# A change to a kernel

A Trainium2 kernel in Tile for eight cores. Each change is traced through the code before it is run; then its result is given, and at the end why.

## The inputs

From the reference program:

~~~python
D_MODEL = 1024
BATCH = 1
SEQ = 256
DEPTH = 2
CHUNK = 128
N_SGU_GROUPS = 8
SGU_WIDTH = D_MODEL
SGU_GROUP = SGU_WIDTH // N_SGU_GROUPS
DIFF_HEAD_DIM = 64
N_DIFF_HEADS = D_MODEL // (2 * DIFF_HEAD_DIM)
DIFF_QK_WIDTH = N_DIFF_HEADS * 2 * DIFF_HEAD_DIM
DIFF_V_WIDTH = N_DIFF_HEADS * 2 * DIFF_HEAD_DIM
Q_BLOCK = 128
ROPE_THETA = 10000.0
N_BRANCH = 2
IN_WIDTH = 2 * SGU_WIDTH + 2 * DIFF_QK_WIDTH + DIFF_V_WIDTH + N_BRANCH * D_MODEL
SPLITS = [SGU_WIDTH, 2 * SGU_WIDTH, 2 * SGU_WIDTH + DIFF_QK_WIDTH,
          2 * SGU_WIDTH + 2 * DIFF_QK_WIDTH,
          2 * SGU_WIDTH + 2 * DIFF_QK_WIDTH + DIFF_V_WIDTH]
D_FF = 2816
ALPHA = (2.0 * DEPTH) ** 0.25
BETA = (8.0 * DEPTH) ** -0.25
LN_EPS = 1e-5
kernel_name = "hybrid_sgu_diffattn_macaron_deepnorm"
_drawn_inputs = setup_float32
def setup_float32(seed: int = 0) -> dict:
    key = jax.random.key(0)
    ks = jax.random.split(key, 20)
    f32 = jnp.float32
    nrm = lambda k, shape, s: jax.random.normal(k, shape, f32) * s
    x = jax.random.normal(ks[0], (BATCH, SEQ, D_MODEL), f32)
    w_in = nrm(ks[1], (DEPTH, D_MODEL, IN_WIDTH), D_MODEL ** -0.5)
    gate_b = nrm(ks[2], (DEPTH, N_BRANCH, D_MODEL), 0.02)
    sgu_ln_g = 1.0 + nrm(ks[3], (DEPTH, SGU_WIDTH), 0.02)
    sgu_ln_b = nrm(ks[4], (DEPTH, SGU_WIDTH), 0.02)
    sgu_w = nrm(ks[5], (DEPTH, N_SGU_GROUPS, CHUNK, CHUNK), CHUNK ** -0.5)
    sgu_b = 1.0 + nrm(ks[6], (DEPTH, N_SGU_GROUPS, CHUNK), 0.02)
    lam = nrm(ks[7], (DEPTH, 4, DIFF_HEAD_DIM), 0.1)
    diff_ln_g = 1.0 + nrm(ks[8], (DEPTH, 2 * DIFF_HEAD_DIM), 0.02)
    w_branch = jnp.concatenate([
        nrm(ks[9], (DEPTH, 1, SGU_WIDTH, D_MODEL), BETA * SGU_WIDTH ** -0.5),
        nrm(ks[10], (DEPTH, 1, DIFF_V_WIDTH, D_MODEL), BETA * DIFF_V_WIDTH ** -0.5)], axis=1)
    w_out = nrm(ks[11], (DEPTH, D_MODEL, D_MODEL), BETA * D_MODEL ** -0.5)
    ffn_w1 = nrm(ks[12], (DEPTH, 2, D_MODEL, D_FF), D_MODEL ** -0.5)
    ffn_w3 = nrm(ks[13], (DEPTH, 2, D_MODEL, D_FF), D_MODEL ** -0.5)
    ffn_w2 = nrm(ks[14], (DEPTH, 2, D_FF, D_MODEL), BETA * D_FF ** -0.5)
    ln_g = 1.0 + nrm(ks[15], (DEPTH, 3, D_MODEL), 0.02)
    ln_b = nrm(ks[16], (DEPTH, 3, D_MODEL), 0.02)
    return {"x": x, "w_in": w_in, "gate_b": gate_b, "sgu_ln_g": sgu_ln_g,
            "sgu_ln_b": sgu_ln_b, "sgu_w": sgu_w, "sgu_b": sgu_b, "lam": lam,
            "diff_ln_g": diff_ln_g, "w_branch": w_branch, "w_out": w_out,
            "ffn_w1": ffn_w1, "ffn_w3": ffn_w3, "ffn_w2": ffn_w2,
            "ln_g": ln_g, "ln_b": ln_b}
def setup_float32(seed=0):
    import zlib
    import numpy as np
    out = dict(_drawn_inputs(seed))
    spreads = {}
    factors = {'gate_b': 8.0,
     'sgu_ln_g': 161.768,
     'sgu_ln_b': 161.522,
     'sgu_b': 96.049,
     'lam': 3.78,
     'diff_ln_g': 33.259}
    for name, (base, spread) in spreads.items():
        noise = np.random.default_rng([zlib.crc32(name.encode()), seed]).standard_normal(out[name].shape)
        drawn = base * np.exp(spread * noise) if base else spread * noise
        out[name] = __import__('jax').numpy.asarray(drawn.astype(out[name].dtype))
    for name, factor in factors.items():
        out[name] = (out[name] * factor).astype(out[name].dtype)
    return out
def setup_inputs():
    return {k: jnp.asarray(v).astype(jnp.bfloat16) for k, v in setup_float32(0).items()}
~~~

## The kernel

This version passes the check below. Lines that stand in the diff are not repeated here, as marked.

~~~python
import math
import numpy as np
import ml_dtypes
from contextlib import ExitStack
from concourse import mybir, bass
import concourse.tile as tile
BF = mybir.dt.bfloat16
F32 = mybir.dt.float32
I32 = mybir.dt.int32
C8 = ("core_a", "core_b", "hbm")
AF = mybir.ActivationFunctionType
OP = mybir.AluOpType
AX = mybir.AxisListType.X
# ... lines 14 to 19 stand in the diff
        "ffn_w3": (None, None, None, C8),
        "ffn_w2": (None, None, C8, None),
        "w_branch": (None, None, None, C8),
        "w_out": (None, C8, None),
        "sgu_w": (None, C8, None, None),
        "sgu_b": (None, C8, None),
        "sgu_ln_g": (None, C8),
        "sgu_ln_b": (None, C8),
        "gate_b": (None, None, C8),
    }
def lam_init(l):
    return 0.8 - 0.6 * math.exp(-0.3 * l)
def kernel(tc, ins, outs):
    nc = tc.nc
    bf = ml_dtypes.bfloat16
    with ExitStack() as es:
        pool = es.enter_context(tc.sbuf_pool(name="sb", bufs=1))
        work = es.enter_context(tc.sbuf_pool(name="wk", bufs=1))
        work2 = es.enter_context(tc.sbuf_pool(name="wk2", bufs=2))
        pmm = es.enter_context(tc.psum_pool(name="pmm", bufs=3))
        pdn = es.enter_context(tc.psum_pool(name="pdn", bufs=2))
        psm = es.enter_context(tc.psum_pool(name="psm", bufs=3))
        es.enter_context(tc.manual_schedule())
        pid = nc.sync.partition_id()
        pidv = nc.vector.partition_id()
        def PS(p, dt=F32):
            return p.tile([128, 512 if dt == F32 else 1024], dt, name="bank")
        ident_np = np.eye(128, dtype=np.float32).astype(bf)
        tril_np = np.tril(np.ones((128, 128), np.float32)).astype(bf)
        neg_np = np.where(np.tril(np.ones((128, 128))) > 0, 0.0, -1e30).astype(np.float32).astype(bf)
        rotT = np.zeros((128, 128), np.float32)
        for m in range(2):
            for d in range(32):
                rotT[m * 64 + d + 32, m * 64 + d] = -1.0
                rotT[m * 64 + d, m * 64 + d + 32] = 1.0
        pos = np.arange(256, dtype=np.float32)
        inv = 10000.0 ** (-np.arange(0, 64, 2, dtype=np.float32) / 64)
# ... lines 57 to 72 stand in the diff
            return i
        idt = pool.tile([128, 128], BF, name="idt")
        nc.scalar.dma_start(out=idt[:], in_=nc.inline_tensor(ident_np, name="idn")[:, :])
# ... lines 76 to 86 stand in the diff
            W3[l, j] = pool.tile([128, 8, 352], BF, name=f"w3_{l}{j}")
            for W, nm in ((W1, "ffn_w1"), (W3, "ffn_w3")):
                n = 8 // parts
                for i in range(parts):
                    dma(W[l, j][:, i * n:(i + 1) * n], ins[nm][l, j].rearrange("(k p) n -> p k n", p=128)[:, i * n:(i + 1) * n])
            W2[l, j] = pool.tile([128, 3, 1024], BF, name=f"w2_{l}{j}")
            dma(W2[l, j][:, 0:2, :], ins["ffn_w2"][l, j, 0:256].rearrange("(c p) n -> p c n", p=128))
            dma(W2[l, j][0:96, 2, :], ins["ffn_w2"][l, j, 256:352])
        def load_mix(l):
            for g in (1, 2, 3, 0, 4, 5, 6):
                WIN[l, g] = pool.tile([128, 8, 128], BF, name=f"win{l}{g}")
                dma(WIN[l, g][:], ins["w_in"][l].rearrange("(k p) n -> p k n", p=128)[:, :, bass.ds(pid * 128 + g * 1024, 128)])
            for b in range(2):
                WB[l, b] = pool.tile([128, 8, 128], BF, name=f"wb{l}{b}")
                dma(WB[l, b][:], ins["w_branch"][l, b].rearrange("(k p) n -> p k n", p=128))
# ... lines 102 to 108 stand in the diff
        load_ffn(1, 1)
        ones = pool.tile([128, 128], BF, name="ones")
# ... lines 111 to 118 stand in the diff
        A8 = "R p S f -> S p R f"
        Rx = [pool.tile([128, 8, 128], BF, name=f"Rx{h}") for h in range(2)]
        HAg = [pool.tile([128, 8, 128], BF, name=f"HA{h}") for h in range(2)]
        HBg = [pool.tile([128, 8, 128], BF, name=f"HB{h}") for h in range(2)]
        STg = [pool.tile([128, 8, 2], F32, name=f"STg{h}") for h in range(2)]
        V = {}
        for h in range(2):
            tp = PS(pmm, BF)
            for k in range(8):
                nc.tensor.transpose(tp[:, k * 128:(k + 1) * 128], xt[h][:, k * 128:(k + 1) * 128], ident)
            tpv = tp[:].rearrange("p (k t) -> p t k", k=8)
# ... lines 130 to 167 stand in the diff
            ls = pool.tile([128, 2, 2], F32, name="ls")
            nc.vector.reduce_sum(out=ls[:], in_=lp[:], axis=AX)
            le = pool.tile([128, 2, 2], F32, name="le")
            nc.scalar.activation(out=le[:], in_=ls[:], func=AF.Exp)
            nlam = pool.tile([128, 2], F32, name="nlam")
            for l in range(2):
                nc.vector.scalar_tensor_tensor(out=nlam[:, l:l + 1], in0=le[:, l, 1:2], scalar=-lam_init(l), in1=le[:, l, 0:1], op0=OP.add, op1=OP.subtract)
            wsm = pool.tile([128, 2, 128], BF, name="wsm")
            WST = pool.tile([128, 2, 128], BF, name="WST")
            EE = pool.tile([128, 2, 128], F32, name="EE")
            rsr = pool.tile([1, 2, 128], BF, name="rsr")
            nc.vector.tensor_tensor(out=wsm[:], in0=wsr[:], in1=tril.unsqueeze(1).to_broadcast([128, 2, 128]), op=OP.mult)
            tp = PS(psm, BF)
            for l in range(2):
                nc.tensor.transpose(tp[:, l * 128:(l + 1) * 128], wsm[:, l], ident)
            nc.vector.tensor_copy(out=WST[:].rearrange("p l t -> p (l t)"), in_=tp[:, 0:256])
            tp = PS(psm)
            nc.tensor.matmul(tp[0:1, 0:256], one1[:, 0:1], WST[:].rearrange("p l t -> p (l t)"), start=True, stop=True)
            nc.vector.tensor_copy(out=rsr[:].rearrange("p l t -> p (l t)"), in_=tp[0:1, 0:256])
            for l in range(2):
                tp = PS(psm)
                nc.tensor.matmul(tp[:, 0:128], brow[:, 0, l, :], rsr[:, l, :], start=True, stop=False)
                nc.tensor.matmul(tp[:, 0:128], one1[0:1, :], brow[:, 1, l, :], start=False, stop=True)
                nc.vector.tensor_copy(out=EE[:, l, :], in_=tp[:, 0:128])
            V.update(hgb=hgb, dgc=dgc, sgc=sgc, nlam=nlam, WST=WST, EE=EE)
        shared = [t[:] for t in XT + Rx + HAg + HBg + STg]
        cc = es.enter_context(tc.collective(replica_groups=[list(range(8))], shared_outs=shared, sems=40))
        nsem = [0]
        v = nc.vector
        H8 = "R (a b) f -> S (R a) b f"
        def xch(dst, src, pat):
            kw = {"rearrange": pat} if pat == A8 else {"repeat": pat}
            s = cc.sems[nsem[0]]
# ... lines 201 to 215 stand in the diff
            for r in range(8):
                nc.tensor.matmul(S[:, 0:128], ident, Rx[h][:, r, :], start=(r == 0), stop=(r == 7))
            y = work.tile([128, 8, 16], F32, name=f"ly{h}")
            v.scalar_tensor_tensor(out=y[:].rearrange("p k t -> p (k t)"), in0=xo[h][:].rearrange("p k t -> p (k t)"), scalar=c, in1=S[:, 0:128], op0=OP.mult, op1=OP.add)
            yb = work.tile([128, 8, 2, 16], BF, name=f"yb{h}")
# ... lines 221 to 244 stand in the diff
                xch(XT[h][:].rearrange("p (r t) k -> p r (t k)", r=8), xs[:].rearrange("p t k -> p (t k)"), R8)
                nc.gpsimd.tensor_tensor(out=xo[h][:], in0=z[:], in1=V["bcol"](l, j), op=OP.add)
            else:
                tp = PS(psm, BF)
                nc.tensor.transpose(tp[:, 0:128], xs[:].rearrange("p t k -> p (t k)"), ident)
                xf = work.tile([128, 128], BF, name=f"xf{h}")
                nc.scalar.copy(out=xf[:], in_=tp[:, 0:128])
                xch(HAg[h][:], xf[:], R8)
                nc.sync.dma_start(out=outs[0][0, h * 128:(h + 1) * 128, :].rearrange("(r t) (k p) -> (t k) r p", t=16, p=128), in_=HAg[h][:])
        def send(h, dn):
            snd = work.tile([128, 8, 8, 16], BF, name=f"snd{h}")
            for eng, i, k0, k1 in ((nc.scalar.copy, 0, 0, 4), (v.tensor_copy, 1, 0, 2), (nc.scalar.copy, 1, 2, 4)):
                eng(out=snd[:, :, i * 4 + k0:i * 4 + k1, :],
# ... lines 258 to 264 stand in the diff
            for W, O in ((W1, P1), (W3, P3)):
                for k in range(8):
                    nc.tensor.matmul(O, W[l, j][:, k, c0:c0 + cw], XT[h][:, :, k], start=(k == 0), stop=(k == 7))
# ... lines 268 to 277 stand in the diff
                cw = CT[ct][1]
                for kk in range(4):
                    k = i * 4 + kk
                    nc.tensor.matmul(dn[i][:, kk * 128:(kk + 1) * 128], W2[l, j][0:cw, ct, k * 128:(k + 1) * 128], live["h", h, ct][0:cw],
                                     start=(ct == 0 and kk == 0), stop=(ct == 2 and kk == 3), skip_group_check=True)
# ... lines 283 to 307 stand in the diff
            nc.scalar.activation(out=dmy[:, 4:5], in_=dmy[:, 0:1], func=f)
        def proj(out, l, g, h):
            for k in range(8):
                nc.tensor.matmul(out, WIN[l, g][:, k, :], XT[h][:, :, k], start=(k == 0), stop=(k == 7))
# ... lines 312 to 318 stand in the diff
            P = PS(pmm)
            projT(P[:, 0:128], l, 1, h)
            vg = work.tile([128, 128], F32, name=f"vg{h}")
            st = work.tile([128, 2], F32, name=f"vst{h}")
            nc.scalar.activation(out=vg[:], in_=P[:, 0:128], func=AF.Gelu, accum_out=st[:, 0:1])
            junk = work2.tile([128, 128], BF, name="junk")
            nc.scalar.activation(out=junk[:], in_=vg[:], func=AF.Square, accum_out=st[:, 1:2])
            xch(STg[h][:], st[:], R8)
            M["vg", h] = vg
        def m_u(l, h):
            P = PS(pmm)
            proj(P[:, 0:128], l, 0, h)
            gu = work.tile([128, 128], F32, name=f"gu{h}")
            nc.scalar.activation(out=gu[:], in_=P[:, 0:128], func=AF.Gelu)
            M["gu", h] = gu
        def m_qk(l, h):
            P = PS(pmm)
# ... lines 336 to 343 stand in the diff
            nc.scalar.copy(out=Vt[:, h, :], in_=P[:, 0:128])
        def m_gate(l, h):
            P = PS(pmm)
            for b in range(2):
                proj(P[:, b * 128:(b + 1) * 128], l, 5 + b, h)
            for b in range(2):
                tg = work.tile([128, 128], F32, name=f"tg{h}{b}")
                nc.scalar.activation(out=tg[:], in_=P[:, b * 128:(b + 1) * 128], func=AF.Tanh, scale=0.5, bias=V["hgb"][:, l * 2 + b:l * 2 + b + 1])
                M["tg", h, b] = tg
        def m_rope(l, h):
# ... lines 354 to 398 stand in the diff
            aa = M["aa", h]
            tp = PS(psm, BF)
            for i in range(h + 1):
                nc.tensor.transpose(tp[:, i * 128:(i + 1) * 128], aa[:, i * 128:(i + 1) * 128], ident)
            aT = work.tile([128, nk], BF, name=f"aT{h}")
            v.tensor_copy(out=aT[:], in_=tp[:, 0:nk])
            O = PS(psm)
            for i in range(h + 1):
                nc.tensor.matmul(O[:, 0:128], aT[:, i * 128:(i + 1) * 128], Vt[:, i, :], start=(i == 0), stop=(i == h))
            ss = work.tile([128, 1], F32, name=f"ss{h}")
            junk = work2.tile([128, 128], BF, name="junk")
            nc.scalar.activation(out=junk[:], in_=O[:, 0:128], func=AF.Square, accum_out=ss[:])
# ... lines 411 to 419 stand in the diff
        def m_hb(l, h):
            tp = PS(psm, BF)
            nc.tensor.transpose(tp[:, 0:128], M["on", h][:], ident)
            hb = work.tile([128, 128], BF, name=f"hb{h}")
            v.tensor_scalar(out=hb[:], in0=tp[:, 0:128], scalar1=V["dgc"][:, l:l + 1], scalar2=None, op0=OP.mult)
            xch(HBg[h][:], hb[:], R8)
# ... lines 426 to 439 stand in the diff
            nc.tensor.matmul(P[:, 0:128], M["vn", h][:], V["WST"][:, l, :], start=True, stop=True)
            sg = work.tile([128, 128], F32, name=f"sgt{h}")
            v.scalar_tensor_tensor(out=sg[:], in0=P[:, 0:128], scalar=V["sgc"][:, l:l + 1], in1=V["EE"][:, l, :], op0=OP.mult, op1=OP.add)
            ha = work.tile([128, 128], BF, name=f"ha{h}")
            v.tensor_tensor(out=ha[:], in0=sg[:], in1=M["gu", h][:], op=OP.mult)
            xch(HAg[h][:], ha[:], R8)
        def m_br(l, h):
            P = PS(pmm)
            for b, H in ((0, HAg), (1, HBg)):
                for r in range(8):
                    nc.tensor.matmul(P[:, b * 128:(b + 1) * 128], WB[l, b][:, r, :], H[h][:, r, :], start=(r == 0), stop=(r == 7))
            M["br", h] = P
        def m_out(l, h):
            P = M["br", h]
            m0 = work.tile([128, 128], F32, name=f"m0{h}")
            m1 = work.tile([128, 128], F32, name=f"m1{h}")
            mb = work.tile([128, 128], BF, name=f"mb{h}")
            v.scalar_tensor_tensor(out=m0[:], in0=M["tg", h, 0][:], scalar=1.0, in1=P[:, 0:128], op0=OP.add, op1=OP.mult)
            v.scalar_tensor_tensor(out=m1[:], in0=M["tg", h, 1][:], scalar=1.0, in1=P[:, 128:256], op0=OP.add, op1=OP.mult)
            v.tensor_tensor(out=mb[:], in0=m0[:], in1=m1[:], op=OP.add)
            dn = [PS(pdn), PS(pdn)]
            for k in range(8):
# ... lines 462 to 471 stand in the diff
            m_gate(l, 0)
            m_score(l, 0)
            m_sgu(l, 0)
            m_v(l, 1)
            m_u(l, 1)
# ... lines 477 to 483 stand in the diff
            m_av(l, 0)
            m_score(l, 1)
            m_rms(l, 0)
            m_exp(l, 1)
            m_hb(l, 0)
            m_sgu(l, 1)
            m_gate(l, 1)
            m_ha(l, 1)
            m_norm(l, 1)
            m_av(l, 1)
            m_rms(l, 1)
            m_br(l, 0)
            m_hb(l, 1)
            m_out(l, 0)
            m_br(l, 1)
            m_out(l, 1)
# ... lines 500 to 506 stand in the diff
            pend = mixer(l, pend)
            pend = ffn(l, 1, pend, last=(l == 1))
        pend[0]()
        pend[1]()
~~~

## The check

Each version is built for the chip and then run in the instruction-level simulator with its race detector on. The run must end, and the outputs must be finite and agree with the reference within bounds. A version can fail by a data race, a semaphore race, a deadlock, NaN or inf, wrong values, a read of memory that it has not written, or a refusal by the build. The simulator fills memory that was never written with NaN and refuses most reads of bytes that still belong to an earlier tile. Tile gives a tile its slot at its first write; tiles of one tag take their slots in the order in which the code first writes them, while other ready work may be reordered; a deadlock over slots is found when the kernel is built. The race detector takes semaphore waits and drains, with what follows from them, as order. Queue order serves between TensorE's matmuls and transposes, except in the row-tile case below; on another engine it does not order a compute instruction's write after an earlier compute instruction's read, whatever the distance. It also counts as data races, when nothing orders them, two engines on one PSUM bank and 32-partition quadrant, reads included; two matmuls from different row tiles of one tiling mode into one bank and quadrant; and two Pool instructions in which different Q7 cores both read or both write the same 16 partitions, the cores being counted from each operand's start partition. A wait on an engine's compute instruction covers its earlier compute instructions. Most reads of SBUF or PSUM bytes last written under another tensor's name are refused, padding included.

## Change 1, to the kernel above

~~~diff
--- before.py
+++ after.py
@@ -14,6 +14,7 @@
 ALPHA = 4.0 ** 0.25
 EPS = 1e-5
 MAGIC = 0x5F3759DF
+RC0, RC1, RC2 = 1.87660740, -1.25211844, 0.375511243
 def input_shard_spec():
     return {
         "ffn_w1": (None, None, None, C8),
@@ -57,16 +58,20 @@
         ang = pos[None, :] * inv[:, None].astype(np.float32)
         cos = np.tile(np.cos(ang), (4, 1))
         sin = np.tile(np.sin(ang), (4, 1))
-        cn = np.concatenate([ident_np.astype(np.float32), tril_np.astype(np.float32), rotT,
+        cos = np.concatenate([cos * 0.125, cos], axis=1)
+        sin = np.concatenate([sin * 0.125, sin], axis=1)
+        cn = np.concatenate([tril_np.astype(np.float32), rotT,
                              cos, sin, neg_np.astype(np.float32)], axis=1).astype(bf)
-        cst = pool.tile([128, 1024], BF, name="cst")
+        cst = pool.tile([128, 1408], BF, name="cst")
         xt = [pool.tile([128, 1024], BF, name=f"xin{h}") for h in range(2)]
         prev = []
+        depth = [4]
         def dma(out, in_, paced=True):
             i = nc.sync.dma_start(out=out, in_=in_)
             if paced:
-                if len(prev) >= 3:
-                    tc.add_manual_dep(i.ins, prev[-3].ins.name,
+                n = depth[0]
+                if len(prev) >= n:
+                    tc.add_manual_dep(i.ins, prev[-n].ins.name,
                                       mybir.DependencyInfo(mybir.DependencyClass.Sync, mybir.DependencyReason.DATA),
                                       reason="pace")
                 prev.append(i)
@@ -76,11 +81,11 @@
         for h in range(2):
             nc.scalar.dma_start(out=xt[h][:], in_=ins["x"][0, h * 128:(h + 1) * 128, :])
         ident = idt[:]
-        tril = cst[:, 128:256]
-        rot = cst[:, 256:384]
-        cosT = cst[:, 384:640]
-        sinT = cst[:, 640:896]
-        neg = cst[:, 896:1024]
+        tril = cst[:, 0:128]
+        rot = cst[:, 128:256]
+        cosT = cst[:, 256:768].rearrange("p (a t) -> p a t", a=2)
+        sinT = cst[:, 768:1280].rearrange("p (a t) -> p a t", a=2)
+        neg = cst[:, 1280:1408]
         W1, W3, W2, WIN, WB, WO = {}, {}, {}, {}, {}, {}
         def load_ffn(l, j, parts=2):
             W1[l, j] = pool.tile([128, 8, 352], BF, name=f"w1_{l}{j}")
@@ -102,7 +107,24 @@
             WO[l] = pool.tile([128, 1024], BF, name=f"wo{l}")
             dma(WO[l][:], ins["w_out"][l])
         load_ffn(0, 0, 2)
+        rows = pool.tile([128, 128], BF, name="rows")
+        nc.vector.memset(rows[:], 0.0)
+        q = nc.sync
+        q.dma_start(out=cst[:], in_=nc.inline_tensor(cn, name="cn")[:, :])
+        q.dma_start(out=rows[0:48, :], in_=ins["ln_g"].ap().rearrange("l j (k p) -> (l j k) p", p=128))
+        q.dma_start(out=rows[48:96, :], in_=ins["ln_b"].ap().rearrange("l j (k p) -> (l j k) p", p=128))
+        q.dma_start(out=rows[96:100, :], in_=ins["gate_b"].ap().rearrange("l j p -> (l j) p"))
+        q.dma_start(out=rows[100:102, :], in_=ins["diff_ln_g"][:, :])
+        q.dma_start(out=rows[102:104, :], in_=ins["sgu_ln_g"][:, :])
+        wsr = pool.tile([128, 2, 128], BF, name="wsr")
+        q.dma_start(out=wsr[:], in_=ins["sgu_w"].ap().rearrange("l o t r -> t (l o) r"))
+        brow = pool.tile([1, 2, 2, 128], BF, name="brow")
+        q.dma_start(out=brow[:, 0], in_=ins["sgu_ln_b"][:, :].unsqueeze(0))
+        q.dma_start(out=brow[:, 1], in_=ins["sgu_b"].ap().rearrange("l o t -> o l t"))
+        lamt = pool.tile([128, 2, 4, 64], BF, name="lamt")
+        q.dma_start(out=lamt[:], in_=ins["lam"][:, :, :].partition_broadcast(128))
         load_mix(0)
+        depth[0] = 2
         load_ffn(0, 1)
         load_ffn(1, 0)
         load_mix(1)
@@ -111,8 +133,6 @@
         nc.vector.memset(ones[:], 1.0 / 1024)
         one1 = pool.tile([128, 128], BF, name="one1")
         nc.vector.memset(one1[:], 1.0)
-        qz = pool.tile([128, 2, 2, 128], BF, name="qz")
-        nc.vector.memset(qz[:], 0.0)
         XT = [pool.tile([128, 128, 8], BF, name=f"XT{h}") for h in range(2)]
         xo = [pool.tile([128, 8, 16], F32, name=f"xo{h}") for h in range(2)]
         R8 = "R p f -> S p R f"
@@ -130,38 +150,22 @@
             nc.vector.tensor_copy(out=XT[h][:, 0:64], in_=tpv[:, 0:64])
             nc.scalar.copy(out=XT[h][:, 64:128], in_=tpv[:, 64:128])
             nc.vector.tensor_copy(out=xo[h][:].rearrange("p k t -> p t k").unsqueeze(1), in_=XT[h][:].rearrange("p (r t) k -> p r t k", r=8)[:, bass.ds(pidv, 1)])
-        rows = pool.tile([128, 128], BF, name="rows")
-        nc.vector.memset(rows[:], 0.0)
-        q = nc.scalar
-        q.dma_start(out=cst[:], in_=nc.inline_tensor(cn, name="cn")[:, :])
-        q.dma_start(out=rows[0:48, :], in_=ins["ln_g"].ap().rearrange("l j (k p) -> (l j k) p", p=128))
-        q.dma_start(out=rows[48:96, :], in_=ins["ln_b"].ap().rearrange("l j (k p) -> (l j k) p", p=128))
-        q.dma_start(out=rows[96:100, :], in_=ins["gate_b"].ap().rearrange("l j p -> (l j) p"))
-        q.dma_start(out=rows[100:102, :], in_=ins["diff_ln_g"][:, :])
-        q.dma_start(out=rows[102:104, :], in_=ins["sgu_ln_g"][:, :])
-        wsr = pool.tile([128, 2, 128], BF, name="wsr")
-        q.dma_start(out=wsr[:], in_=ins["sgu_w"].ap().rearrange("l o t r -> t (l o) r"))
-        brow = pool.tile([1, 2, 2, 128], BF, name="brow")
-        q.dma_start(out=brow[:, 0], in_=ins["sgu_ln_b"][:, :].unsqueeze(0))
-        q.dma_start(out=brow[:, 1], in_=ins["sgu_b"].ap().rearrange("l o t -> o l t"))
-        lamt = pool.tile([128, 2, 4, 64], BF, name="lamt")
-        q.dma_start(out=lamt[:], in_=ins["lam"][:, :, :].partition_broadcast(128))
         def derived_emit():
             cols = pool.tile([128, 128], F32, name="cols")
             tp = PS(psm, BF)
             nc.tensor.transpose(tp[:, 0:128], rows[:], ident)
             nc.vector.tensor_copy(out=cols[:], in_=tp[:, 0:128])
-            V["gcol"] = lambda l, j: g16[:, (l * 3 + j) * 8:(l * 3 + j) * 8 + 8].unsqueeze(2).to_broadcast([128, 8, 16])
+            V["gcol"] = lambda l, j: gs[:, (l * 3 + j) * 8:(l * 3 + j) * 8 + 8].unsqueeze(2).to_broadcast([128, 8, 16])
             V["bcol"] = lambda l, j: cols[:, 48 + (l * 3 + j) * 8:48 + (l * 3 + j) * 8 + 8].unsqueeze(2).to_broadcast([128, 8, 16])
             hgb = pool.tile([128, 4], F32, name="hgb")
             nc.vector.tensor_scalar(out=hgb[:], in0=cols[:, 96:100], scalar1=0.5, scalar2=None, op0=OP.mult)
             dgc = pool.tile([128, 2], F32, name="dgc")
             for l in range(2):
-                nc.vector.tensor_scalar(out=dgc[:, l:l + 1], in0=cols[:, 100 + l:101 + l], scalar1=(1.0 - lam_init(l)) / 16, scalar2=None, op0=OP.mult)
-            g16 = pool.tile([128, 48], F32, name="g16")
-            nc.vector.tensor_scalar(out=g16[:], in0=cols[:, 0:48], scalar1=1.0 / 16, scalar2=None, op0=OP.mult)
+                nc.vector.tensor_scalar(out=dgc[:, l:l + 1], in0=cols[:, 100 + l:101 + l], scalar1=(1.0 - lam_init(l)) * 128.0 ** 0.5, scalar2=None, op0=OP.mult)
+            gs = pool.tile([128, 48], F32, name="gs")
+            nc.vector.tensor_scalar(out=gs[:], in0=cols[:, 0:48], scalar1=RC2, scalar2=None, op0=OP.mult)
             sgc = pool.tile([128, 2], F32, name="sgc")
-            nc.vector.tensor_scalar(out=sgc[:], in0=cols[:, 102:104], scalar1=1.0 / 16, scalar2=None, op0=OP.mult)
+            nc.vector.tensor_scalar(out=sgc[:], in0=cols[:, 102:104], scalar1=1024.0, scalar2=None, op0=OP.mult)
             lp = pool.tile([128, 2, 2, 64], F32, name="lp")
             lv = lamt[:].rearrange("p l (a b) d -> p l a b d", b=2)
             nc.vector.tensor_tensor(out=lp[:], in0=lv[:, :, :, 0, :], in1=lv[:, :, :, 1, :], op=OP.mult)
@@ -201,15 +205,6 @@
             nsem[0] += 1
             inc = cc.remote_dma_broadcast_einops(dst, src, remote_sem=s, **kw)
             cc.wait_inc(s, inc, acquire=[dst])
-        def rsqrt16(x, shape, tag):
-            y = work.tile(shape, F32, name="y" + tag)
-            t = work.tile(shape, F32, name="t" + tag)
-            v.tensor_scalar(out=y[:].bitcast(I32), in0=x.bitcast(I32), scalar1=-0.5, scalar2=float(MAGIC), op0=OP.mult, op1=OP.add)
-            for c in (-3.0, -12.0):
-                v.tensor_tensor(out=t[:], in0=y[:], in1=y[:], op=OP.mult)
-                v.tensor_tensor(out=t[:], in0=t[:], in1=x, op=OP.mult)
-                v.scalar_tensor_tensor(out=y[:], in0=t[:], scalar=c, in1=y[:], op0=OP.add, op1=OP.mult)
-            return y
         live = {}
         def red1(h, c):
             S = PS(psm)
@@ -221,24 +216,34 @@
             nc.scalar.square(out=yb[:, :, 1], in_=y[:])
             v.tensor_copy(out=yb[:, :, 0], in_=y[:])
             live[h] = (y, yb)
-        def red2(h, l, j, eps, last=False):
+        def red2(h, l, j, eps, last=False, fill=()):
             y, yb = live[h]
+            fill = list(fill)
             bc = lambda a: a.unsqueeze(1).to_broadcast([128, 8, 16])
             st = PS(psm)
             for k in range(8):
                 nc.tensor.matmul(st[:, 0:32], ones[:], yb[:, k].rearrange("p a t -> p (a t)"), start=(k == 0), stop=(k == 7))
-            mu = work.tile([128, 32], F32, name=f"mu{h}")
-            v.tensor_copy(out=mu[:], in_=st[:, 0:32])
-            yg = work.tile([128, 8, 16], F32, name=f"yg{h}")
-            nc.gpsimd.tensor_tensor(out=yg[:], in0=y[:], in1=bc(mu[:, 0:16]), op=OP.subtract)
-            nc.gpsimd.tensor_tensor(out=yg[:], in0=yg[:], in1=V["gcol"](l, j), op=OP.mult)
-            m2 = work.tile([128, 16], F32, name=f"m2{h}")
-            v.tensor_tensor(out=m2[:], in0=mu[:, 0:16], in1=mu[:, 0:16], op=OP.mult)
-            va = work.tile([128, 16], F32, name=f"va{h}")
-            v.scalar_tensor_tensor(out=va[:], in0=mu[:, 16:32], scalar=eps, in1=m2[:], op0=OP.add, op1=OP.subtract)
-            rs = rsqrt16(va[:], [128, 16], f"ln{h}")
-            z = work.tile([128, 8, 16], F32, name=f"z{h}")
-            v.tensor_tensor(out=z[:], in0=yg[:], in1=bc(rs[:]), op=OP.mult)
+            w = lambda n, sh=(128, 16): work.tile(list(sh), F32, name=f"{n}{h}")
+            m2, va, y0, t, q2 = w("m2"), w("va"), w("y0"), w("t"), w("q2")
+            yc, yg, z = w("yc", (128, 8, 16)), w("yg", (128, 8, 16)), w("z", (128, 8, 16))
+            mu = w("mu")
+            v.tensor_copy(out=mu[:], in_=st[:, 0:16])
+            v.tensor_tensor(out=yc[:], in0=y[:], in1=bc(st[:, 0:16]), op=OP.subtract)
+            v.tensor_tensor(out=m2[:], in0=mu[:], in1=mu[:], op=OP.mult)
+            nc.gpsimd.tensor_tensor(out=yg[:], in0=yc[:], in1=V["gcol"](l, j), op=OP.mult)
+            v.scalar_tensor_tensor(out=va[:], in0=st[:, 16:32], scalar=eps, in1=m2[:], op0=OP.add, op1=OP.subtract)
+            if fill:
+                fill.pop(0)()
+            v.tensor_scalar(out=y0[:].bitcast(I32), in0=va[:].bitcast(I32), scalar1=-0.5, scalar2=float(MAGIC), op0=OP.mult, op1=OP.add)
+            nc.gpsimd.tensor_tensor(out=yg[:], in0=yg[:], in1=bc(y0[:]), op=OP.mult)
+            v.tensor_tensor(out=t[:], in0=y0[:], in1=y0[:], op=OP.mult)
+            if fill:
+                fill.pop(0)()
+            v.tensor_tensor(out=t[:], in0=t[:], in1=va[:], op=OP.mult)
+            v.scalar_tensor_tensor(out=q2[:], in0=t[:], scalar=RC1 / RC2, in1=t[:], op0=OP.add, op1=OP.mult)
+            for f in fill:
+                f()
+            v.scalar_tensor_tensor(out=z[:], in0=bc(q2[:]), scalar=RC0 / RC2, in1=yg[:], op0=OP.add, op1=OP.mult)
             xs = work.tile([128, 16, 8], BF, name=f"xs{h}")
             v.tensor_tensor(out=xs[:].rearrange("p t k -> p k t"), in0=z[:], in1=V["bcol"](l, j), op=OP.add)
             if not last:
@@ -258,7 +263,7 @@
                     in_=dn[i][:].rearrange("p (k r t) -> p r k t", k=4, r=8)[:, :, k0:k1, :])
             xch(Rx[h][:], snd[:].rearrange("p r k t -> p r (k t)"), A8)
         CT = [(0, 128), (128, 128), (256, 96)]
-        def up(l, j, h, ct):
+        def up_mm(l, j, h, ct):
             c0, cw = CT[ct]
             P = PS(pmm)
             P1, P3 = P[0:cw, 0:128], P[0:cw, 128:256]
@@ -268,10 +273,13 @@
             t = work2.tile([128, 128], F32, name=f"ft{ct}")
             nc.scalar.activation(out=t[0:cw], in_=P1, func=AF.Tanh, scale=0.5)
             a = work2.tile([128, 128], F32, name=f"fa{ct}")
-            v.scalar_tensor_tensor(out=a[0:cw], in0=t[0:cw], scalar=1.0, in1=P1, op0=OP.add, op1=OP.mult)
             hh = work2.tile([128, 128], BF, name=f"fh{ct}")
-            v.tensor_tensor(out=hh[0:cw], in0=a[0:cw], in1=P3, op=OP.mult)
             live["h", h, ct] = hh
+            return [lambda: v.scalar_tensor_tensor(out=a[0:cw], in0=t[0:cw], scalar=1.0, in1=P1, op0=OP.add, op1=OP.mult),
+                    lambda: v.tensor_tensor(out=hh[0:cw], in0=a[0:cw], in1=P3, op=OP.mult)]
+        def up(l, j, h, ct):
+            for f in up_mm(l, j, h, ct):
+                f()
         def down(l, j, h):
             dn = [PS(pdn), PS(pdn)]
             for i, ct in ((0, 0), (0, 1), (1, 0), (1, 1), (0, 2), (1, 2)):
@@ -283,25 +291,26 @@
             send(h, dn)
         def ffn(l, j, pend, last=False):
             jj, c, eps = (0 if j == 0 else 2), 4 * ALPHA, 16 * EPS
-            up(l, j, 0, 0)
             if pend:
                 pend[0]()
-            up(l, j, 0, 1)
-            if pend:
-                pend[1]()
+                f = up_mm(l, j, 0, 0)
+                pend[1](f)
+                up(l, j, 0, 1)
             else:
+                up(l, j, 0, 0)
+                up(l, j, 0, 1)
                 derived_emit()
             up(l, j, 0, 2)
             down(l, j, 0)
             up(l, j, 1, 0)
             up(l, j, 1, 1)
             red1(0, c)
-            up(l, j, 1, 2)
-            red2(0, l, jj, eps, last)
+            f = up_mm(l, j, 1, 2)
+            red2(0, l, jj, eps, last, f)
             if j == 0:
                 dummy(AF.Gelu)
             down(l, j, 1)
-            return [lambda: red1(1, c), lambda: red2(1, l, jj, eps, last)]
+            return [lambda: red1(1, c), lambda f=(): red2(1, l, jj, eps, last, f)]
         dmy = pool.tile([1, 8], F32, name="dmy")
         v.memset(dmy[:], 0.0)
         def dummy(f):
@@ -312,7 +321,9 @@
         def projT(out, l, g, h):
             for k in range(8):
                 nc.tensor.matmul(out, XT[h][:, :, k], WIN[l, g][:, k, :], start=(k == 0), stop=(k == 7))
-        kT = pool.tile([128, 256], BF, name="kT")
+        QK = pool.tile([128, 2, 2, 128], BF, name="QK")
+        mhalf = pool.tile([128, 1], F32, name="mhalf")
+        nc.gpsimd.memset(mhalf[:], -0.5)
         Vt = pool.tile([128, 2, 128], BF, name="Vt")
         M = {}
         def m_v(l, h):
@@ -336,8 +347,8 @@
             proj(P[:, 0:128], l, 2, h)
             proj(P[:, 128:256], l, 3, h)
             qk = work.tile([128, 256], BF, name=f"qk{h}")
-            v.tensor_copy(out=qk[:], in_=P[:, 0:256])
             M["qk", h] = qk
+            return [lambda: v.tensor_copy(out=qk[:], in_=P[:, 0:256])]
         def m_val(l, h):
             P = PS(pmm)
             projT(P[:, 0:128], l, 4, h)
@@ -354,45 +365,43 @@
             qk = M["qk", h]
             Rp = PS(psm)
             nc.tensor.matmul(Rp[:, 0:256], rot, qk[:], start=True, stop=True)
-            cs = cosT[:, h * 128:(h + 1) * 128].unsqueeze(1).to_broadcast([128, 2, 128])
-            sn = sinT[:, h * 128:(h + 1) * 128].unsqueeze(1).to_broadcast([128, 2, 128])
+            cs = cosT[:, :, h * 128:(h + 1) * 128]
+            sn = sinT[:, :, h * 128:(h + 1) * 128]
             r1 = work.tile([128, 2, 128], F32, name=f"r1{h}")
             r2 = work.tile([128, 2, 128], F32, name=f"r2{h}")
             nc.gpsimd.tensor_tensor(out=r1[:], in0=qk[:].rearrange("p (a t) -> p a t", a=2), in1=cs, op=OP.mult)
             v.tensor_tensor(out=r2[:], in0=Rp[:, 0:256].rearrange("p (a t) -> p a t", a=2), in1=sn, op=OP.mult)
-            v.tensor_tensor(out=kT[:, h * 128:(h + 1) * 128], in0=r1[:, 1], in1=r2[:, 1], op=OP.add)
-            for m in range(2):
-                sl = slice(m * 64, (m + 1) * 64)
-                v.tensor_tensor(out=qz[sl, h, m, :], in0=r1[sl, 0], in1=r2[sl, 0], op=OP.add)
+            v.tensor_tensor(out=QK[:, h], in0=r1[:], in1=r2[:], op=OP.add)
         def m_score(l, h):
             nk = (h + 1) * 128
             S = PS(pmm)
             for m in range(2):
-                nc.tensor.matmul(S[:, m * nk:(m + 1) * nk], qz[:, h, m, :], kT[:, 0:nk], start=(m == 0), stop=False, skip_group_check=True)
+                sl = slice(m * 64, (m + 1) * 64)
+                for i in range(h + 1):
+                    nc.tensor.matmul(S[:, m * nk + i * 128:m * nk + (i + 1) * 128], QK[sl, h, 0, :], QK[sl, i, 1, :], start=(m == 0 and i == 0), stop=False, skip_group_check=True)
             for m in range(2):
                 nc.tensor.matmul(S[:, (m + 1) * nk - 128:(m + 1) * nk], ident, neg, start=False, stop=(m == 1), skip_group_check=True)
             mx = work.tile([128, 2], F32, name=f"mx{h}")
-            v.reduce_max(out=mx[:], in_=S[:, 0:2 * nk].rearrange("p (m k) -> p m k", m=2), axis=AX)
-            v.tensor_scalar(out=mx[:], in0=mx[:], scalar1=-0.125, scalar2=None, op0=OP.mult)
+            v.reduce_max(out=mx[:], in_=S[:, 0:2 * nk].rearrange("p (m k) -> p m k", m=2), axis=AX, negate=True)
             M["S", h] = (S, mx)
         def m_exp(l, h):
             nk = (h + 1) * 128
             S, mx = M["S", h]
             p = work.tile([128, 2, nk], F32, name=f"p{h}")
             se = work.tile([128, 2], F32, name=f"se{h}")
-            for m in (1, 0):
-                nc.scalar.activation(out=p[:, m, :], in_=S[:, m * nk:(m + 1) * nk], func=AF.Exp, scale=0.125, bias=mx[:, m:m + 1], accum_out=se[:, m:m + 1])
-            M["p", h] = (p, se)
+            for m in range(2):
+                nc.scalar.activation(out=p[:, m, :], in_=S[:, m * nk:(m + 1) * nk], func=AF.Exp, bias=mx[:, m:m + 1], accum_out=se[:, m:m + 1])
+            e2 = work.tile([128, 1], F32, name=f"e2{h}")
+            nc.gpsimd.tensor_scalar(out=e2[:], in0=se[:, 0:1], scalar1=se[:, 0:1], scalar2=128.0 * EPS, op0=OP.mult, op1=OP.mult)
+            M["p", h] = (p, se, e2)
         def m_norm(l, h):
             nk = (h + 1) * 128
-            p, se = M["p", h]
-            ri = work.tile([128, 2], F32, name=f"ri{h}")
-            v.reciprocal(out=ri[:, 1:2], in_=se[:, 1:2])
-            v.tensor_tensor(out=ri[:, 1:2], in0=ri[:, 1:2], in1=V["nlam"][:, l:l + 1], op=OP.mult)
-            v.tensor_scalar(out=p[:, 1, :], in0=p[:, 1, :], scalar1=ri[:, 1:2], scalar2=None, op0=OP.mult)
-            v.reciprocal(out=ri[:, 0:1], in_=se[:, 0:1])
+            p, se, e2 = M["p", h]
+            ri = work.tile([128, 1], F32, name=f"ri{h}")
+            v.reciprocal(out=ri[:], in_=se[:, 1:2])
+            v.tensor_scalar(out=ri[:], in0=ri[:], scalar1=V["nlam"][:, l:l + 1], scalar2=se[:, 0:1], op0=OP.mult, op1=OP.mult)
             aa = work.tile([128, nk], BF, name=f"aa{h}")
-            v.scalar_tensor_tensor(out=aa[:], in0=p[:, 0, :], scalar=ri[:, 0:1], in1=p[:, 1, :], op0=OP.mult, op1=OP.add)
+            v.scalar_tensor_tensor(out=aa[:], in0=p[:, 1, :], scalar=ri[:], in1=p[:, 0, :], op0=OP.mult, op1=OP.add)
             M["aa", h] = aa
         def m_av(l, h):
             nk = (h + 1) * 128
@@ -411,9 +420,10 @@
             M["O", h] = (O, ss)
         def m_rms(l, h):
             O, ss = M["O", h]
-            va = work.tile([128, 1], F32, name=f"ova{h}")
-            v.tensor_scalar(out=va[:], in0=ss[:], scalar1=1.0 / 128, scalar2=EPS, op0=OP.mult, op1=OP.add)
-            rs = rsqrt16(va[:], [128, 1], f"at{h}")
+            e2 = M["p", h][2]
+            rs = work.tile([128, 1], F32, name=f"ors{h}")
+            nc.gpsimd.tensor_tensor(out=e2[:], in0=ss[:], in1=e2[:], op=OP.add)
+            nc.gpsimd.tensor_tensor(out=rs[:], in0=e2[:], in1=mhalf[:], op=OP.pow)
             on = work.tile([128, 128], BF, name=f"on{h}")
             v.tensor_scalar(out=on[:], in0=O[:, 0:128], scalar1=rs[:], scalar2=None, op0=OP.mult)
             M["on", h] = on
@@ -426,14 +436,16 @@
         def m_sgu(l, h):
             sm = work.tile([128, 2], F32, name=f"sm{h}")
             v.reduce_sum(out=sm[:], in_=STg[h][:].rearrange("p r s -> p s r"), axis=AX)
-            v.tensor_scalar(out=sm[:], in0=sm[:], scalar1=1.0 / 1024, scalar2=None, op0=OP.mult)
             m2 = work.tile([128, 1], F32, name=f"sm2{h}")
-            v.tensor_tensor(out=m2[:], in0=sm[:, 0:1], in1=sm[:, 0:1], op=OP.mult)
+            v.tensor_scalar(out=m2[:], in0=sm[:, 0:1], scalar1=sm[:, 0:1], scalar2=EPS * 1024.0 * 1024.0, op0=OP.mult, op1=OP.subtract)
+            mean = work.tile([128, 1], F32, name=f"smu{h}")
+            v.tensor_scalar(out=mean[:], in0=sm[:, 0:1], scalar1=1.0 / 1024, scalar2=None, op0=OP.mult)
             va = work.tile([128, 1], F32, name=f"sva{h}")
-            v.scalar_tensor_tensor(out=va[:], in0=sm[:, 1:2], scalar=EPS, in1=m2[:], op0=OP.add, op1=OP.subtract)
-            rs = rsqrt16(va[:], [128, 1], f"sg{h}")
+            v.scalar_tensor_tensor(out=va[:], in0=sm[:, 1:2], scalar=1024.0, in1=m2[:], op0=OP.mult, op1=OP.subtract)
+            rs = work.tile([128, 1], F32, name=f"srs{h}")
+            nc.gpsimd.tensor_tensor(out=rs[:], in0=va[:], in1=mhalf[:], op=OP.pow)
             vn = work.tile([128, 128], BF, name=f"vn{h}")
-            v.tensor_scalar(out=vn[:], in0=M["vg", h][:], scalar1=sm[:, 0:1], scalar2=rs[:], op0=OP.subtract, op1=OP.mult)
+            v.tensor_scalar(out=vn[:], in0=M["vg", h][:], scalar1=mean[:], scalar2=rs[:], op0=OP.subtract, op1=OP.mult)
             M["vn", h] = vn
         def m_ha(l, h):
             P = PS(psm)
@@ -462,10 +474,10 @@
                 nc.tensor.matmul(dn[k // 4][:, (k % 4) * 128:(k % 4 + 1) * 128], WO[l][:, k * 128:(k + 1) * 128], mb[:], start=True, stop=True, skip_group_check=True)
             send(h, dn)
         def mixer(l, pend):
+            pend[0]()
             m_v(l, 0)
-            pend[0]()
-            m_qk(l, 0)
-            pend[1]()
+            f = m_qk(l, 0)
+            pend[1](f)
             m_u(l, 0)
             m_rope(l, 0)
             m_val(l, 0)
@@ -477,7 +489,7 @@
             dummy(AF.Exp)
             m_ha(l, 0)
             m_exp(l, 0)
-            m_qk(l, 1)
+            m_qk(l, 1)[0]()
             m_norm(l, 0)
             m_rope(l, 1)
             m_val(l, 1)
@@ -500,7 +512,7 @@
             c, eps = 2 * ALPHA, 4 * EPS
             red1(0, c)
             red2(0, l, 1, eps)
-            return [lambda: red1(1, c), lambda: red2(1, l, 1, eps)]
+            return [lambda: red1(1, c), lambda f=(): red2(1, l, 1, eps, False, f)]
         pend = None
         for l in range(2):
             pend = ffn(l, 0, pend)
~~~

### Trace

**Step 1. Hunks in order.**
- Constants `RC0, RC1, RC2` added.
- `cst` grows from 1024 to 1408 columns. The identity leaves it, and cos/sin are doubled, one half scaled by 0.125.
- `dma` pacing reads `depth[0]`, 4 and later 2.
- Views `tril`, `rot`, `cosT`, `sinT`, `neg` move.
- The `rows`, `wsr`, `brow`, `lamt` loads move earlier, from the scalar queue to sync.
- `qz` and its memset are removed.
- `g16` becomes `gs`; the scales of `dgc` and `sgc` change.
- `rsqrt16` is removed; `red2` is rewritten with `fill` closures.
- `up` is split into `up_mm` plus two closures; `ffn` is reordered.
- `kT` is replaced by `QK` [128,2,2,128]; `mhalf` is added.
- `m_qk` returns a closure; `m_rope` writes all of `QK[:, h]` at once.
- `m_score` contracts over 64 partitions for each m, into one `pmm` bank.
- `m_exp`, `m_norm`, `m_rms`, `m_sgu` move scaling; `m_rms` and `m_sgu` use Pool `pow`.
- `mixer` is reordered.

**Step 2. Do the constant views match the new layout?** The concatenation is tril 128, rotT 128, cos 512, sin 512, neg 128, which is 1408. The starts are 0, 128, 256, 768 and 1280. `cosT` rearranged with a=2 gives a=0 scaled and a=1 plain, 256 columns each. In `m_qk` columns 0:128 come from group 2 (q) and 128:256 from group 3 (k), so q carries the 0.125. The layout agrees, and `ident` comes from `idt`, loaded separately.

**Step 3. Do the moved loads precede their readers?** `rows` is allocated, memset by VectorE, then overwritten in rows 0:104 by sync DMAs. `derived_emit` transposes it later. All go through Tile tiles under the same names, so write-after-write and read-after-write order is recorded. Rows 104:128 hold the memset zeros. `tril` is read only in `derived_emit`, after the `cst` DMA. Pacing at n=4 adds an edge from a new DMA to `prev[-4]`, an earlier instruction, so no cycle arises.

**Step 4. Is the new inverse root right?** y0 is the magic estimate and t = y0²·va. Then q2 = (t + RC1/RC2)·t, and z = (q2 + RC0/RC2)·yg with yg = yc·g·RC2·y0. The product is yc·g·y0·(RC0 + RC1·t + RC2·t²). At t=1 the sum is 1.87660740 − 1.25211844 + 0.375511243 = 1.000000. It is a second-order step, and `gs` carries RC2 exactly once.

**Step 5. Operands in `red2`.** `yc` takes `y` from SBUF and `st` from PSUM, one PSUM tensor. `va` takes `st` and `m2`, again one. The Pool operations read `yc`, `gs`, `yg` and `y0`, all SBUF. PSUM is kept away from GpSimd. Each of `m2`, `va`, `y0`, `t`, `q2`, `mu` is written before it is read. Pool's `yg` updates span the same 128 partitions, so each Q7 core keeps its own sixteen.

**Step 6. Can `fill` tie up slots?** In `ffn` with `pend`, `pend[0]()` comes first, then `up_mm(l,j,0,0)` takes a `pmm` bank, and `pend[1](f)` takes `psm` banks. The two closures read P1 and P3 inside `red2`, before `up(l,j,0,1)` asks for another bank. `hh` is put in `live` before it is written, but `down` comes after. The closures bind locals of one `up_mm` call, so no late rebinding occurs. `m_qk` behaves alike: `f` runs inside `pend[1](f)`, before `m_rope` reads `qk`.

**Step 7. Attention algebra.** `ri` = nlam·se0/se1, and `aa` = p0 + ri·p1, which is se0 times the old value. Then `ss` is scaled by se0², and `e2` = se0²·128·EPS. The result (ss+e2)^−0.5 cancels se0 and leaves 1/√128, which `dgc` restores with `128.0 ** 0.5`. The order p0, p1 and `se` columns agrees. `reduce_max(..., negate=True)` gives minus the max of already scaled scores, matching `bias=mx` without a scale.

**Step 8. SGU algebra.** m2 = sum² − EPS·1024², va = 1024·sumsq − m2 = 1024²·(var+EPS). The power −0.5 yields 1/(1024·σ), and `sgc` multiplies by 1024. This agrees. `mhalf` is memset on Pool, read by Pool on the same partitions. Whether `pow` is accepted on GpSimd the Trainium skill does not say; nothing printed makes it illegal.

**Step 9. What did `qz` do, and what replaces it?** Formerly `qz[:, h, m, :]` was a full 128-partition operand with zeros outside `sl`, so every score matmul used all 128 rows. Now:
`nc.tensor.matmul(S[:, m * nk + i * 128:...], QK[sl, h, 0, :], QK[sl, i, 1, :], start=(m == 0 and i == 0), ...)`.
For m=0, `sl` is partitions 0:64; for m=1 it is 64:128. The numerical sum is the same, since the dropped rows contributed zero. The start partition picks the row tile: the TensorE page of the Trainium skill takes the row position from where the operands start in SBUF. So m=0 sits on row tile 0 and m=1 on row tile 64, both 64 rows by 128 columns, one tiling mode.

**Step 10. Where do the two land?** `S = PS(pmm)` is one 2 KiB bank. With h=0, nk=128: m=0 writes columns 0:128 and m=1 writes columns 128:256, both on partitions 0:128, so all four quadrants. With h=1, nk=256: m=0 writes 0:128 and 128:256, then m=1 writes 256:384 and 384:512. Columns are disjoint, but the bank and quadrants are shared. The PSUM page of the Trainium skill states that different row tiles must not access one bank at the same time, that software must synchronise them, and that such a pair raises the collision even at disjoint columns.

**Step 11. Does anything order them?** For h=0 the two matmuls are consecutive: (m=0,i=0), then (m=1,i=0). No other instruction, wait or drain stands between. Both inputs come from the same `QK[:, 0]` write, so m=1 needs no wait of its own on a later producer. Tile gives two TensorE instructions queue order only, and the check excludes queue order across row tiles. For h=1 the middle pair (m=0,i=1), (m=1,i=0) is in the same state. The suspicion stands, on every schedule.

**Step 12. Remaining parts of that bank.** The `start` flag is set once, on m=0, i=0, clearing the bank's bits; the m=1 columns then overwrite on clear bits, provided the first has gone ahead. The `ident`, `neg` matmuls use 128 rows and accumulate. Values would be right in order; the fault is the missing order itself.

**Step 13. Weighing.** Layout, algebra, slots and operands close. A build refusal over `pow` is only possible. The first `m_score(0, 0)` places two row tiles into one bank and its quadrants with nothing between them. The forecast is a data race reported there.

Verdict before the run: it fails with a data race (chance of passing: 6 in 100).

### Result

The version failed with a data race.

~~~text
concourse.bass_interp.WorkerRaceCondition: Worker process crashed during simulation: 1 (exit code 1), 2 (exit code 1), 3 (exit code 1), 4 (exit code 1), 5 (exit code 1), 6 (exit code 1), 7 (exit code 1), 8 (exit code 1)
Worker 1 raised bass_rust.PsumBankConflict: PSUM bank conflict (core 0): PE WRITE(bank_690) and the earlier PE WRITE(bank_690) both use PSUM bank 0, partitions 0-31, and nothing orders them: the earlier instruction is PE instruction #516 and engine PE is only synchronized with PE instructions through #466. PSUM collision: two Tensor Engine matmuls from different row tiles (stationary operands at SBUF partitions 0 and 64, tiling mode 64x128) write the same PSUM bank quadrant (partitions 0-127 and 0-127) without ordering. The PE array runs different row tiles of one tiling mode concurrently; on  [cut]
Prior Instruction I-691 :  PE Matmult out=[dt.float32@bank_690_set:[[512, 128], [1, 128]]] in=[dt.bfloat16@QK_261_set+128:[[512, 64], [1, 128]], dt.bfloat16@QK_261_set:[[512, 64], [1, 128]]] start_tensor_calc=True stop_tensor_calc=False tile_size=(64, 128) tile_position=(0, 0) ldweights=False  layer=timed_kernel
Current Instruction I-692 :  PE Matmult out=[dt.float32@bank_690_set+128:[[512, 128], [1, 128]]] in=[dt.bfloat16@QK_261_set+32896:[[512, 64], [1, 128]], dt.bfloat16@QK_261_set+32768:[[512, 64], [1, 128]]] start_tensor_calc=False stop_tensor_calc=False tile_size=(64, 128) tile_position=(64, 0) ldweights=False  layer=timed_kernel
Prior Instruction Traceback:
File "kernel.py", line 519, in kernel
pend = mixer(l, pend)
File "kernel.py", line 485, in mixer
m_score(l, 0)
File "kernel.py", line 381, in m_score
nc.tensor.matmul(S[:, m * nk + i * 128:m * nk + (i + 1) * 128], QK[sl, h, 0, :], QK[sl, i, 1, :], start=(m == 0 and i == 0), stop=False, ski
~~~

## Trying a fix

Steps 9 to 11 found it. I-691 (m=0, tile position (0, 0)) and I-692 (m=1, position (64, 0)) both write `bank_690`; PE is synchronized only through #466, short of #516. A PSUM tile for each m removes the pair; the idle `pdn` supplies the second.

~~~diff
--- before.py
+++ after.py
@@ -375,13 +375,14 @@
         def m_score(l, h):
             nk = (h + 1) * 128
-            S = PS(pmm)
+            S = [PS(pmm), PS(pdn)]
             for m in range(2):
                 sl = slice(m * 64, (m + 1) * 64)
                 for i in range(h + 1):
-                    nc.tensor.matmul(S[:, m * nk + i * 128:m * nk + (i + 1) * 128], QK[sl, h, 0, :], QK[sl, i, 1, :], start=(m == 0 and i == 0), stop=False, skip_group_check=True)
+                    nc.tensor.matmul(S[m][:, i * 128:(i + 1) * 128], QK[sl, h, 0, :], QK[sl, i, 1, :], start=(i == 0), stop=False, skip_group_check=True)
             for m in range(2):
-                nc.tensor.matmul(S[:, (m + 1) * nk - 128:(m + 1) * nk], ident, neg, start=False, stop=(m == 1), skip_group_check=True)
+                nc.tensor.matmul(S[m][:, nk - 128:nk], ident, neg, start=False, stop=True, skip_group_check=True)
             mx = work.tile([128, 2], F32, name=f"mx{h}")
-            v.reduce_max(out=mx[:], in_=S[:, 0:2 * nk].rearrange("p (m k) -> p m k", m=2), axis=AX, negate=True)
+            for m in range(2):
+                v.reduce_max(out=mx[:, m:m + 1], in_=S[m][:, 0:nk], axis=AX, negate=True)
             M["S", h] = (S, mx)
         def m_exp(l, h):
@@ -391,5 +392,5 @@
             se = work.tile([128, 2], F32, name=f"se{h}")
             for m in range(2):
-                nc.scalar.activation(out=p[:, m, :], in_=S[:, m * nk:(m + 1) * nk], func=AF.Exp, bias=mx[:, m:m + 1], accum_out=se[:, m:m + 1])
+                nc.scalar.activation(out=p[:, m, :], in_=S[m][:, 0:nk], func=AF.Exp, bias=mx[:, m:m + 1], accum_out=se[:, m:m + 1])
             e2 = work.tile([128, 1], F32, name=f"e2{h}")
             nc.gpsimd.tensor_scalar(out=e2[:], in0=se[:, 0:1], scalar1=se[:, 0:1], scalar2=128.0 * EPS, op0=OP.mult, op1=OP.mult)
~~~

Each bank now receives one 64-row tile, and its own `start` on i=0 clears its bits. The pools stay at eight banks. Between `m_score` and `m_exp` nothing else takes `pdn`, and `m_out` asks for it only later, so no slot cycle appears. The `ident` matmul uses another tiling mode in the same bank, outside the stated rule. A second fault, such as a Pool `pow` value or an exchange order, could still have been hidden; passing is likelier than not. Chance of passing: 77 in 100.

The patched version passed the check.

The run confirms that one bank for each row tile removes the race, at h=0 and h=1, and shows no second fault; the patched version was not run on a chip. The patch cures the fault and adds no wait between the two m. `QK` and the 64-row contraction stay. It gives up the single `reduce_max` over both m and holds a `pdn` bank from `m_score` to `m_exp`. The printed lines show no other such pair.

## Why change 1 failed

The deciding rule stands in the Trainium skill's PSUM page: different row tiles of one tiling mode must not write one bank and quadrant unordered, and queue order does not serve between them. Before the change, the full-height `qz[:, h, m, :]`, zero outside each half, kept every score matmul on all 128 rows, so both m could share a bank.

On a chip. The hazard is real there too: the PSUM page measured error 1004 for such pairs at 4 or more fp32 columns per matmul, and these write 128 each (this kernel not run on a chip).

The trace in hindsight. The forecast was right, and steps 9 to 11 decided it.

Step 10 overstates its page: "raises the collision even at disjoint columns". The page measures disjoint columns for two different engines; for row tiles it says only one bank and quadrant. The message itself shows disjoint columns, 0 and 128.

Step 3's "`tril` is read only in `derived_emit`" holds, since every line left out of the kernel stands in the diff. Step 5's list leaves out the Pool operation in `red2` that writes `xo`; it reads `z` and `cols`, also SBUF, so the conclusion stands. The sums of steps 2, 4, 7 and 8 recount correctly. The patched version keeps Pool `pow`, so the build doubt of steps 8 and 13 is settled for build and simulator. The h=1 pair of step 11 was not reached in the failing run.

To carry over. When an edit slices a matmul's contraction partitions, check the start partition of each operand: matmuls on different row tiles of one tiling mode that write the same PSUM bank and quadrant need real ordering, even for disjoint columns, or else a change that takes them out of that case, such as separate banks or one row tile.
